# A change to a kernel

A Trainium2 kernel in Tile. Each change is traced through the code before it is run; then its result is given, and at the end why.

## The inputs

From the reference program:

~~~python
D_MODEL = 1024
BATCH = 1
SEQ = 512
DEPTH = 2
CHUNK = 64
N_META = 16
N_HEADS_A = 8
HEAD_DIM = 64
D_A = N_HEADS_A * HEAD_DIM
N_IDX_HEADS = 8
IDX_DIM = HEAD_DIM
TOPK_MAX = 256
POOL_WINDOWS = (2, 4, 8, 16)
N_POOL_GROUPS = len(POOL_WINDOWS)
D_B = D_MODEL // 2
POOL_GROUP_DIM = D_B // N_POOL_GROUPS
Q_BLOCK = 128
ROPE_THETA = 10000.0
EPS = 1e-6
NEG_INF = -1e30
IN_WIDTHS = (D_A, HEAD_DIM, HEAD_DIM, D_A, D_B, D_B, N_IDX_HEADS * IDX_DIM, IDX_DIM, N_IDX_HEADS, 2 * D_MODEL)
D_IN = sum(IN_WIDTHS)
kernel_name = 'hybrid_dsa_pool_gated_block'
_drawn_inputs = setup_inputs
def setup_inputs(seed: int = 0) -> dict:
    key = jax.random.key(seed)
    ks = jax.random.split(key, 12)
    def nrm(k, shape, scale):
        return scale * jax.random.normal(k, shape, jnp.float32)
    return {
        'x': nrm(ks[0], (BATCH, SEQ, D_MODEL), 1.0),
        'meta_tokens': nrm(ks[1], (N_META, D_MODEL), 1.0),
        'norm_gain': 1.0 + nrm(ks[2], (DEPTH, D_MODEL), 0.05),
        'w_in': nrm(ks[3], (DEPTH, D_MODEL, D_IN), D_MODEL ** -0.5),
        'q_norm_gain': 1.0 + nrm(ks[4], (DEPTH, HEAD_DIM), 0.05),
        'k_norm_gain': 1.0 + nrm(ks[5], (DEPTH, HEAD_DIM), 0.05),
        'pool_w': nrm(ks[6], (DEPTH, N_POOL_GROUPS, POOL_GROUP_DIM, POOL_GROUP_DIM), POOL_GROUP_DIM ** -0.5),
        'pool_b': nrm(ks[7], (DEPTH, D_B), 0.02),
        'pool_scale': 1.0 + nrm(ks[8], (DEPTH, D_B), 0.1),
        'w_branch_a': nrm(ks[9], (DEPTH, D_A, D_MODEL), D_A ** -0.5),
        'w_branch_b': nrm(ks[10], (DEPTH, D_B, D_MODEL), D_B ** -0.5),
        'w_out': nrm(ks[11], (DEPTH, D_MODEL, D_MODEL), D_MODEL ** -0.5),
    }
def setup_inputs(seed=0):
    import zlib
    import numpy as np
    out = dict(_drawn_inputs(seed))
    spreads = {}
    factors = {'q_norm_gain': 8.0, 'k_norm_gain': 8.0, 'pool_b': 6.016}
    for name, (base, spread) in spreads.items():
        noise = np.random.default_rng([zlib.crc32(name.encode()), seed]).standard_normal(out[name].shape)
        drawn = base * np.exp(spread * noise) if base else spread * noise
        out[name] = jnp.asarray(drawn.astype(out[name].dtype))
    for name, factor in factors.items():
        out[name] = (out[name] * factor).astype(out[name].dtype)
    return out
~~~

## The kernel

This version passes the check below. Parts that the changes do not touch are left out, as marked.

~~~python
from collections import deque
from contextlib import ExitStack, nullcontext
import concourse.bass as bass
import concourse.tile as tile
from concourse import mybir
from concourse._compat import with_exitstack
F32 = mybir.dt.float32
F32R = mybir.dt.float32r
AF = mybir.ActivationFunctionType
OP = mybir.AluOpType
AX = mybir.AxisListType
D = 1024
KT = D // 128
T = 528
# ... lines 15 to 23 left out
NCOL = 968
LB = 6
PB = 4
# ... lines 27 to 43 left out
class Metered:
    def __init__(self, engine, cost):
        self.engine, self.cost, self.us = engine, cost, 0.0
    def __getattr__(self, name):
        fn = getattr(self.engine, name)
        def call(*a, **k):
            self.us += self.cost(name, *a)
            return fn(*a, **k)
# ... lines 52 to 70 left out
def tile_block(ctx: ExitStack, tc: tile.TileContext, x, meta, w_in, pool_w, w_a, w_b, w_out, rows, hgain, c_tab, out):
    nc = tc.nc
    act, gp = nc.scalar, nc.gpsimd
    pe, dve = Metered(nc.tensor, pe_cost), Metered(nc.vector, dve_cost)
    one = ctx.enter_context(tc.tile_pool(name="one", bufs=1))
    wpool = ctx.enter_context(tc.tile_pool(name="wpool", bufs=2))
    tmp = ctx.enter_context(tc.tile_pool(name="tmp", bufs=2))
    psum = ctx.enter_context(tc.tile_pool(name="psum", bufs=4, space=bass.MemoryType.PSUM))
    ctx.enter_context(tc.manual_schedule(engines={mybir.EngineType.PE, mybir.EngineType.DVE}))
    def f(ap):
        return ap.bitcast(F32)
    BANKS = {"d": 3, "a": 4, "v": 1}
    def bank(tag, dt=F32):
        return psum.tile([128, 512], dt, tag=tag, name=tag, bufs=BANKS[tag])
    def w_rows(w, c0, cols):
        return w.rearrange("(k p) e -> p k e", p=128)[:, :, c0:c0 + cols]
    chunks = []
# ... lines 88 to 99 stand in the diff
        mixed |= set(range(len(chunks), len(chunks) + 8))
        chunks += [[(wi[:, :, c:c + 256], 0)] for c in (*mb, 2760, 3016, 3272, 3528)]
        chunks += [[(w_rows(w_a[l], c, 512), 0)] for c in (0, 512)]
        chunks += [[(w_rows(w_out[l], c, 256), 0)] for c in (0, 256, 512, 768)]
    W = {"load": 0, "prep": 0, "use": 0}
    raws, ready = {}, {}
    def w_place():
        c = W["load"]
        W["load"] += 1
        kt = chunks[c][0][0].shape[1]
        raws[c] = [wpool.tile([128, kt // 2, 2048 // kt], F32, tag="raw", name="raw", bufs=4) for s in range(2)]
        return c
    def w_fetch(c, s):
        kt = chunks[c][0][0].shape[1]
        for src, o in chunks[c]:
            nc.sync.dma_start(raws[c][s][:, :, o:o + src.shape[2]], src[:, s * kt // 2:(s + 1) * kt // 2, :])
    def w_load():
        if W["load"] < len(chunks):
# ... lines 118 to 127 left out
    def w_tile():
        return wpool.tile([128, 1024], F32R, tag="w", name="w", bufs=8)
    def w_prep_enqueue(casts_first=False, after=None):
        c = W["prep"]
        if c >= len(chunks):
            return
        W["prep"] += 1
        kt = chunks[c][0][0].shape[1]
# ... lines 136 to 142 left out
        parts = ready[c] = ([], [])
        def split(which):
            t = w_tile()
            if c in turned:
                parts[which].extend(t.rearrange("p (a k e) -> p k a e", a=2, k=4)[:, k] for k in range(4))
                return t.rearrange("p (a h d) -> p a h d", a=2, d=32)
            t = t.rearrange("p (k e) -> p k e", e=cols)
            parts[which].extend(t[:, k] for k in range(kt // 2))
            return t
        def raw_of(s):
            return raws[c][s].rearrange("p k (h a d) -> p a (k h) d", a=2, d=32) if c in turned else raws[c][s]
        his = {}
        def high(s):
            his[s] = split(0)
            act.copy(his[s], raw_of(s))
# ... lines 158 to 162 left out
        def second():
            low(0)
            high(1)
        def minus(s):
            t = split(1)
            act.activation(t, raws[c][s], AF.Copy, scale=-1.0)
            gp.dma_start(t, raws[c][s], accum_op=OP.add)
        def plus(s):
            t = split(0)
            act.copy(t, raws[c][s])
# ... lines 173 to 175 left out
        def highs():
            with tc.issue_after(after) if after else nullcontext():
# ... lines 178 to 183 left out
        else:
            prep_q.extend((lambda: high(0), second, lambda: low(1)))
    def mixed_prep(c):
# ... lines 187 to 190 left out
        def hi(n):
            t = w_tile().rearrange("p (s k e) -> p s k e", s=2, k=4)
            ops[n] = t
            act.copy(t[:, 0], blk[src[n]])
# ... lines 195 to 200 left out
        def i1():
            lo("a11")
            mix(dve, "a11", "a11", "a21", OP.subtract)
            hi("a12")
        def i2():
            lo("a12")
            blk["s2"] = tmp.tile([128, 544], F32, tag="L", name="s2", bufs=LB)[:, :512].rearrange(
                "p (k e) -> p k e", k=4)
            mix(dve, "s2", "a22", "a11", OP.subtract)
            mix(dve, "a21", "a21", "a22", OP.add)
        def i3():
            hi("s2")
        def i4():
            lo("s2")
            mix(dve, "a12", "a12", "s2", OP.subtract)
# ... lines 216 to 229 left out
        def counted(fn):
            def item():
                fn()
# ... lines 233 to 235 left out
        return [counted(fn) for fn in (i0, i1, i2, i3, i4, i5, i6, i7, i8)]
# ... lines 237 to 250 left out
    def later(fn, n=2):
        pend.append((count[0] + n, fn))
# ... lines 253 to 282 left out
        while spare[0] > 0 and sel:
            before = dve.us
            try:
                next(sel[0])
            except StopIteration:
                sel.popleft()
            spare[0] -= dve.us - before
        seen[1] = dve.us
    def flush():
        while pend:
            pend.popleft()[1]()
    def drain():
        while fill:
            pump()
    consts = one.tile([128, NCOL], F32, name="consts")
# ... lines 298 to 304 stand in the diff
    ones = one.tile([128, 1], F32, name="ones")
    dve.memset(ones, 1.0)
    act.activation(warm, ones, AF.Exp)
    idle = tmp.tile([128, 544], F32R, tag="L", name="idle", bufs=LB)
    gp.memset(f(idle), 0.0)
    gp.tensor_copy(idle[:, :512], f(idle[:, :512]))
    def spin(n):
        ps = bank("d")
        for _ in range(n):
            pe.matmul(ps[:, :512], idle[:, :128], idle[:, :512], start=True, stop=True)
# ... lines 315 to 324 stand in the diff
    dma(gains, bass.AP(tensor=hgain.tensor, offset=hgain.offset + 128, ap=[[0, 128], [64, 2], [1, 64]]))
    for h in range(4):
        dma(gq[32 * h:32 * h + 32].rearrange("p l a -> p (l a)"),
            bass.AP(tensor=hgain.tensor, offset=hgain.offset, ap=[[1, 32], [32, 4]]))
    w_fetch(kv, 1)
    for s in range(2):
        w_fetch(first, s)
    for t in range(2, 4):
        dma(xt[:, t, :], x[0, t * 128:(t + 1) * 128, :])
    ident = consts[:, 0:128]
    rect = consts[:, 128:192].rearrange("p (g c) -> p g c", g=4)
    repl = consts[:16, 192:320]
    hmask = consts[:, 320:328]
    ctab = consts[:, 328:648].rearrange("p (t d) -> p t d", t=5)
    stab = consts[:, 648:968].rearrange("p (t d) -> p t d", t=5)
    identr = one.tile([128, 128], F32R, name="identr")
    act.copy(identr, ident)
# ... lines 342 to 345 left out
    RES = [one.tile([128, KT, T], F32, tag="R", name="res")]
    dram = ctx.enter_context(tc.tile_pool(name="dram", bufs=1, space=bass.MemoryType.DRAM))
    KK = one.tile([128, 2, T], F32R, name="KK")
    KI = {}
    V = one.tile([128, 4, 64], F32, name="V")
    VM = one.tile([16, 64], F32, name="VM")
    wab = one.tile([128, 4, NH], F32, name="wab")
    wsg = one.tile([128, 4, NH], F32, name="wsg")
    CS = one.tile([128, 2, T], F32, name="CS")
    heads4 = one.tile([128, 4], F32, name="heads4")
    alt = one.tile([128, 1], F32, name="alt")
    BV = one.tile([128, 4, 2, 64], F32, name="BV")
    RQ = one.tile([128, 4, NH], F32, name="RQ")
    qm = one.tile([128, NH, 16], F32R, name="qm")
    rqm = one.tile([128, 1], F32, name="rqm")
    NR = one.tile([128, 4, NH], F32, name="NR")
    def small(n, name):
        return tmp.tile([128, n], F32, tag=f"sm{n}", name=name, bufs=6)
    def sheet(n, name):
        if n > HB:
# ... lines 366 to 372 stand in the diff
            gp.memset(alt[32 * h:32 * h + 32], 2.0 * (h % 2) - 1.0)
        for c, tab in enumerate((ctab, stab)):
            for ts_ in ((0, 1, 2), (3, 4)):
                tp = bank("a")
                a = TOK[ts_[0]][0]
                for t in ts_:
                    s, m = TOK[t]
                    for o in (0, 64):
                        pe.matmul(tp[o:o + 64, s - a:s - a + m], tab[:m, t], ident[:m, :m], start=True, stop=True)
                e = s + m
                act.activation(CS[:, c, a:e], tp[:, :e - a], AF.Copy, scale=alt if c else 1.0)
    def inv_rms(o, i, eng=gp):
        half = mhalf[:o.shape[0], :1].to_broadcast(list(o.shape))
        if i is not None:
            eng.tensor_scalar(o, i, EPS, None, op0=OP.add)
        gp.tensor_tensor(o, o, half, op=OP.pow)
    hhi = one.tile([128, KT, T], F32R, name="hhi")
    hlo = one.tile([128, KT, T], F32R, name="hlo")
    H = hhi, hlo
    NF = [None]
    def norm_half(l, hf, rstd, lag=1, pool=(1, 3, 5, 7)):
        a, n = (0, HB) if hf == 0 else (HB, T - HB)
# ... lines 395 to 398 left out
        if hf == 0:
            NF[0] = [one.tile([128, 4, T], F32, tag=tag, name="nf") for tag in ("Ahi", "Alo")]
        nf = [NF[0][k // 4][:, k % 4, a:a + n] for k in range(KT)]
        for k in range(KT + lag):
            if k < KT:
# ... lines 404 to 406 left out
                end = act.copy(hhi[:, k, a:a + n], t)
            if k >= lag:
                j = k - lag
                (gp if j in pool else dve).tensor_sub(hlo[:, j, a:a + n], nf[j], f(hhi[:, j, a:a + n]))
        return end.ins
    def plain_mm(ps, t, k, raw):
        s, m = TOK[t]
        pe.matmul(ps[:m, :KV], NF[0][k // 4][:, k % 4, s:s + m], raw[k // 4][:, k % 4, :KV], start=k == 0,
                  stop=k == KT - 1)
    def plain_trio(raw, mid):
        pss = [bank("v"), bank("d"), bank("d")]
        for k in range(KT):
# ... lines 419 to 421 left out
        for k in range(KT):
            plain_mm(pss[0], 0, k, raw)
        return pss
    def plain_group(t, raw):
        ps = bank("d")
        for k in range(KT):
# ... lines 428 to 431 left out
    def dense(w, mt_, a, n, rhs=H, kt=KT, late=False, turn=False):
        ps = bank("d")
        def part(wk):
            if turn:
                return wk[:, mt_]
            return wk[:, mt_ * 128:(mt_ + 1) * 128]
        steps = [(w[0], r, k) for k in range(kt) for r in rhs] + [(w[1], rhs[0], k) for k in range(kt)]
        if late:
            steps.sort(key=lambda e: e[1] is rhs[1])
        parts = max(n * kt // 1024, 1)
        for e, (ww, r, k) in enumerate(steps):
            pe.matmul(ps[:, :n], part(ww[k]), r[:, k, a:a + n], start=e == 0, stop=e == len(steps) - 1)
            if (e + 1) % (len(steps) // parts) == 0 and e + 1 < len(steps):
                (group_done if (e + 1) * 4 // len(steps) == 2 and parts == 4 else half_done)()
        return ps
    def kv_post(l, t, ps):
        s, m = TOK[t]
        p2 = ps[:m, :256].rearrange("p (g c) -> p g c", g=2)[:, :, 0:64]
        sq = tmp.tile([128, 64], F32, tag="tt", name="sq", bufs=TB)
# ... lines 451 to 454 left out
        t1 = tmp.tile([128, HB], F32, tag="tt", name="t1", bufs=TB)
        t2 = tmp.tile([128, HB], F32, tag="tt", name="t2", bufs=TB)
        v1 = t1[:m, :128].rearrange("p (g d) -> p g d", g=2)
        kg = t2[:m, 128:256].rearrange("p (g d) -> p g d", g=2)
        act.copy(kg[:, 1], p2[:, 1])
        dve.tensor_tensor(kg[:, 0], p2[:, 0], gains[:m, l], op=OP.mult)
        dve.tensor_tensor(t2[:m, :128].rearrange("p (g a d) -> p g a d", g=2, a=2),
                          kg.rearrange("p g (a d) -> p g a d", a=2)[:, :, ::-1, :],
                          stab[:m, t].rearrange("p (a d) -> p a d", a=2)[:, None].to_broadcast([m, 2, 2, 32]), op=OP.mult)
        dve.tensor_tensor(v1, kg, ctab[:m, t, None, :].to_broadcast([m, 2, 64]), op=OP.mult)
        if t:
            act.activation(V[:, t - 1, :], ps[:, 64:128], AF.Copy, scale=0.5)
            act.activation(wab[:, t - 1], ps[:, 192:200], AF.Abs, scale=IDX_SCALE)
            act.activation(wsg[:, t - 1], ps[:, 192:200], AF.Sign, scale=-1.0 if t == 1 else 1.0)
        else:
            act.activation(VM, ps[:m, 64:128], AF.Copy, scale=0.5)
            def meta_values():
                rp = bank("a")
                pe.matmul(rp[:, :64], repl, VM, start=True, stop=True)
                for h in range(NH):
# ... lines 475 to 481 stand in the diff
            dve.tensor_scalar(t1[:m, :64], t1[:m, :64], rk[:m], None, op0=OP.mult)
            act.copy(k4[:, :, 0], b1)
        def third():
            dve.tensor_sub(k4[:, :, 1], b1, f(k4[:, :, 0]))
        def trans():
            tp = bank("a", F32R)
            for j in range(4):
                pe.transpose(tp[:, j * 128:j * 128 + m], ks[:m, j, :], identr[:m, :m])
            t4 = f(tp).rearrange("p (g j c) -> p g j c", g=2, j=2)
            act.copy(KK[:, :, s:s + m], t4[:, 0, :, :m])
            act.copy(KI[0][:, :, s:s + m], t4[:, 1, :, :m])
# ... lines 493 to 506 stand in the diff
                sq[b] = tmp.tile([128, HB], F32, tag="tt", name="sq", bufs=TB)[:, :n]
                act.activation(sq[b], ps[:, :n], AF.Square, scale=HD ** -0.5)
# ... lines 509 to 533 stand in the diff
            sp = bank("a")
            for x_ in range(2):
                o = TOK[1 + 2 * hf + x_][0] - a
                pe.matmul(sp[:, 4 * x_:4 * x_ + 4], sq[0][:, o:o + 128], heads4, start=True, stop=True)
            r = RQ[:, 2 * hf:2 * hf + 2, 4 * g:4 * g + 4]
            dve.tensor_scalar(r, sp[:, :8].rearrange("p (t h) -> p t h", t=2), EPS, None, op0=OP.add)
            gp.tensor_tensor(r, r, mhalf[:, :, None].to_broadcast([128, 2, 4]), op=OP.pow)
            if a == 0:
                qm2 = tmp.tile([128, 4, 16], F32, tag="qm2", name="qm2", bufs=1)
                dve.tensor_tensor(qm2, heads4[:, :, None].to_broadcast([128, 4, 16]),
                                  sq[0][:, None, 0:16].to_broadcast([128, 4, 16]), op=OP.mult)
                def meta_norms():
                    sp = bank("a")
                    o = slice(64 * g, 64 * g + 64)
                    pe.matmul(sp[o, 0:1], qm2.rearrange("p h c -> p (h c)"), ones, start=True, stop=True)
# ... lines 549 to 567 stand in the diff
            group_done()
    SC = {}
    def index_steps(i, g, qS):
        n = NK[i]
        for hh in range(4):
            h = 4 * g + hh
            r = tmp.tile([128, 544], F32, tag="L", name="r", bufs=LB)
            for o, w in KPARTS[i]:
                ps = bank("a")
                pe.matmul(ps[:, :w], qS[:, hh, :], KI[0][:, 0, o:o + w], start=True, stop=False)
                pe.matmul(ps[:, :w], qS[:, hh, :], KI[0][:, 1, o:o + w], start=False, stop=True)
                e = min(w, n - o)
                act.activation(r[:, n - 1::-1] if i == 0 else r[:, o:o + e], ps[:, :e], AF.Relu,
                               scale=wab[:, i, h:h + 1])
            later(lambda h=h, r=r: accumulate(i, h, r), 1)
            yield
    def accumulate(i, h, r):
        n = NK[i]
        if h == 0:
            SC[i] = tmp.tile([128, n], F32, tag=f"sc{i}", name=f"sc{i}", bufs=1)
            dve.tensor_scalar(SC[i], r[:, :n], wsg[:, i, 0:1], 0.0, op0=OP.mult, op1=OP.add)
        else:
            dve.scalar_tensor_tensor(SC[i], r[:, :n], wsg[:, i, h:h + 1], SC[i], op0=OP.mult, op1=OP.add)
        if h == NH - 1:
# ... lines 592 to 595 left out
            if i % 2:
                sel.append(topk_steps([i - 1, i]))
# ... lines 598 to 616 left out
    def attention(ensure):
        st, pvs, pms, turned = {}, {}, {}, []
        def logits(u):
            i, j = divmod(u, 4)
            if j == 0:
                ensure(i)
                pms[i] = tmp.tile([128, NH, 16], F32, tag="pm", name="pm")
                dve.tensor_scalar(NR[:, i], RQ[:, i], -1.0, None, op0=OP.mult)
            st[u] = []
            for hh in range(2):
                h = 2 * j + hh
                qS = QS[i, h // 4][:, h % 4, :]
                for pi, (o, w) in enumerate(KPARTS[i]):
# ... lines 630 to 632 left out
                    st[u].append((hh, pi, o, w, ps))
        def soft(u):
# ... lines 635 to 637 left out
            L = {}
            for hh, pi, o, w, ps in st[u]:
                if pi == 0:
                    L[hh] = tmp.tile([128, 544], F32, tag="L", name="lt", bufs=LB)
                e = min(w, n - o)
                dve.tensor_tensor_reduce(L[hh][:, o:o + e], ps[:, :e], SC[i][:, n - 1::-1] if i == 0 else SC[i][:, o:o + e], 1.0,
                                         3e38 if pi == 0 else mn[:, hh:hh + 1], op0=OP.add, op1=OP.min,
                                         accum_out=mn[:, hh:hh + 1])
            dve.tensor_tensor(mn, mn, RQ[:, i, 2 * j:2 * j + 2], op=OP.mult)
            for hh in range(2):
                h = 2 * j + hh
                act.activation(L[hh][:, :n], L[hh][:, :n], AF.Exp, scale=NR[:, i, h:h + 1], bias=mn[:, hh:hh + 1],
                               accum_out=sm[:, hh:hh + 1])
            st[u] = L, sm
        def scale(u):
            i, j = divmod(u, 4)
            n = NK[i]
            L, sm = st[u]
            rs = small(2, "rs")
            dve.reciprocal(rs, sm)
            for hh in range(2):
                act.activation(L[hh][:, 16:n], L[hh][:, 16:n], AF.Copy, scale=rs[:, hh:hh + 1])
                (gp if j < 3 else dve).tensor_scalar(pms[i][:, 2 * j + hh, :], L[hh][:, 0:16], rs[:, hh:hh + 1], None, op0=OP.mult)
            st[u] = L
        def turn(u):
            i = u // 4
            L = st[u]
            pts = []
            for b0 in range(1, i + 2, 2):
                bs = [b for b in (b0, b0 + 1) if b <= i + 1]
                tp = bank("a")
                for x_, b in enumerate(bs):
                    for p in range(2):
                        c = (2 * x_ + p) * 128
                        pe.transpose(tp[:, c:c + 128], L[p][:, TOK[b][0]:TOK[b][0] + 128], ident)
                pt = ptile("pt")[:, :512].rearrange("p (a c) -> p a c", a=4)
                act.copy(pt[:, :2 * len(bs)], tp[:, :256 * len(bs)].rearrange("p (a c) -> p a c", c=128))
                pts.append((bs, pt))
            st[u] = pts
        def values(u):
# ... lines 678 to 680 left out
            for bs, pt in st.pop(u):
                for x_, b in enumerate(bs):
# ... lines 683 to 685 left out
        def meta_turn(i):
            tp = bank("a")
            pe.transpose(tp[:, :128], pms[i].rearrange("p h c -> p (h c)"), ident)
            pt = tmp.tile([128, 128], F32, tag="ptm", name="ptm", bufs=1)
            act.copy(pt, tp[:, :128])
# ... lines 691 to 695 left out
        def gated(i):
# ... lines 697 to 699 left out
            split_q.append((s, 128))
        for u in range(-1, 17):
# ... lines 702 to 708 left out
            if u >= 1:
                turned.append(u - 1)
                if u % 4 == 0 or (u > 8 and u % 2 == 0):
                    while turned:
                        values(turned.pop(0))
# ... lines 714 to 723 left out
    def meta_attn():
        ps = bank("a")
# ... lines 726 to 731 left out
        lt = tmp.tile([128, 544], F32, tag="L", name="lt", bufs=LB)
# ... lines 733 to 743 left out
        pt = ptile("pt")[:, :128].rearrange("p (a b c) -> p a b c", a=4, b=2)
        act.copy(pt[:16], tp[:16, :128].rearrange("p (a b c) -> p a b c", a=4, b=2))
# ... lines 746 to 752 left out
        split_q.append((0, 16))
        yield
    def sums_of_h(l, s0, n2):
        ts_ = one.tile([128, 2, 2, 4, T // 2], F32R, tag="R", name="hsum")
# ... lines 757 to 760 left out
        def sums(g):
            k = slice(2 * g, 2 * g + 2)
            a0, a1, b0, b1 = nf[0][:, k, c0], nf[0][:, k, c1], nf[1][:, k, c0], nf[1][:, k, c1]
            dve.tensor_tensor(a0, a1, a0, op=OP.subtract)
            dve.tensor_tensor(a1, b1, a1, op=OP.subtract)
            dve.tensor_tensor(b1, b1, a0, op=OP.subtract)
            dma(far[:, 0, g], a0)
            act.copy(ts_[:, 1, 0, k, :n2], a1)
            act.copy(ts_[:, 0, 0, k, :n2], b1)
        def lows(g):
            k = slice(2 * g, 2 * g + 2)
            a1, b0, b1 = nf[0][:, k, c1], nf[1][:, k, c0], nf[1][:, k, c1]
            dve.tensor_tensor(b0, b0, b1, op=OP.subtract)
            dma(far[:, 1, g], b0)
# ... lines 775 to 777 left out
        def fetch(w, g):
            if (w, g) == (0, 1):
                back[w, g] = [(slice(k, k + 1), sheet(n2, "hsheet")[:, None, :n2]) for k in (2, 3)]
            else:
                t = tmp.tile([128, T], F32, tag="B", name="hsheet", bufs=8) if w == 0 else sheet(T, "hsheet")
                back[w, g] = [(slice(2 * g, 2 * g + 2), t[:, :2 * n2].rearrange("p (k c) -> p k c", k=2))]
            for k, t in back[w, g]:
                dma(t, far[:, w, g, k.start - 2 * g:k.stop - 2 * g])
        def high(w, g):
            if w == 0 and not t1_:
                t1_.append(one.tile([128, 2, 4, T // 2], F32R, tag="Alo", name="hsum1"))
            for k, t in back[w, g]:
                act.copy(H[0][:, k, c1] if w else t1_[0][:, 0, k, :n2], t)
# ... lines 791 to 795 left out
        late = deque([lambda: fetch(1, 0), lambda: fetch(1, 1), lambda: high(1, 0), lambda: low(1, 0),
# ... lines 797 to 811 left out
        return early, late, last_sum, operands
    ROLES = [(0, 1, 2), (2, 0, 1), (1, 2, 0)]
    NEEDS = {"a11": 1, "a12": 2, "s2": 4, "s1": 5, "s3": 6, "s4": 7, "a22": 8}
    def mix_gates(zb, ta, s0, n2, operands, splits, alos):
        base = popped[0] - progress[W["use"]]
        for q in range(8):
# ... lines 818 to 824 left out
            def product(ps, name, start):
# ... lines 826 to 828 left out
                for k in range(4):
                    for e, (x, y) in enumerate(((0, 0), (0, 1), (1, 0))):
# ... lines 831 to 837 left out
            def gate(eh, t, src, in_sheet):
                j = 2 * q + eh
                cs = slice(s0 + t * n2, s0 + (t + 1) * n2)
                if q < 4:
                    th = src if in_sheet else sheet(n2, "th")[:, :n2]
                    act.activation(th, src, AF.Tanh, scale=0.5)
                    d = zb[:, j, cs]
                    later(lambda: dve.scalar_tensor_tensor(d, th, 1.0, d, op0=OP.add, op1=OP.mult), 2)
                else:
                    act.activation(ta[j - KT][:, cs], src, AF.Tanh, scale=0.5)
            def total(eh, t, ps, part):
                o = sheet(n2, "c")[:, :n2]
                dve.tensor_tensor(o, ps[:, :n2], part, op=OP.add)
                gate(eh, t, o, True)
            def out(ps, name):
                o = sheet(n2, name)[:, :n2]
                act.copy(o, ps[:, :n2])
                return o
            if q >= 4:
                for j in (2 * q - KT, 2 * q + 1 - KT):
                    ta[j] = tmp.tile([128, T], F32, tag="B", name="ta", bufs=8)
# ... lines 859 to 886 left out
    def x_half(hf, after=None):
        a, n = (0, HB) if hf == 0 else (HB, T - HB)
        ts_ = (0, 1, 2) if hf == 0 else (3, 4)
        for t in ts_:
            s, m = TOK[t]
            src = mt if t == 0 else xt[:, t - 1, :]
            with tc.issue_after(after) if after else nullcontext():
                squared = act.activation(junk[:m], src, AF.Square, scale=D ** -0.5, accum_out=ss0[:m, t:t + 1]).ins
        for c in (slice(0, 2), slice(2, 3)) if hf == 0 else (slice(3, 5),):
            inv_rms(rstd[:, c], ss0[:, c])
        for t in ts_:
            s, m = TOK[t]
            src = mt if t == 0 else xt[:, t - 1, :]
            kk = KT if t == 0 else 4
            for k0 in range(0, KT, kk):
                tp = bank("v" if t == 0 else "a")
                if (t, k0) == (1, 0):
                    spin(2)
                for k in range(kk):
                    c = (k0 + k) * 128
                    pe.transpose(tp[:, k * m:(k + 1) * m], src[:, c:c + 128], ident[:m, :m])
# ... lines 908 to 918 stand in the diff
    for l in range(2):
        full = [(0, 0, HB, 0), (1, HB, T - HB, 0)]
        halves = full if l == 0 else [(1, 16, T - 16, 0)]
        KI[0] = one.tile([128, 2, T], F32R, tag="C", name="KI")
        rate[0] = R_IDX
        def index_queries(hf, g, w, between=None):
            qi = [tmp.tile([128, 4, 128], F32R, tag="B", name="qi", bufs=8) for _ in range(2)]
            query_pair(l, g, hf, w, False, qi, between)
            for x_ in range(2):
                later(lambda x_=x_: fill.append(index_steps(2 * hf + x_, g, qi[x_])), FI - 1)
        kv = W["use"] + 1
        pss = plain_trio(raws[kv], hooks[0])
        if l == 0:
            w_prep_enqueue(True)
        w = chunk()
        W["use"] += 1
        if l == 0:
            x_half(1, halved)
# ... lines 937 to 956 left out
        kept = dram.tile([128, KT, T], F32, name=f"kept{l}")
        def keep(t):
            for k in (2 * t, 2 * t + 1):
                dma(kept[:, k, :], RES[0][:, k, :])
        for hf in range(2):
            index_queries(hf, 1, w, lambda b, hf=hf: keep(2 * hf + b))
        s0, n2 = (0, T // 2) if l == 0 else (16, (T - 16) // 2)
        early, late, last_sum, operands = sums_of_h(l, s0, n2)
        def queries(g):
            w = chunk()
            for hf in range(2):
                dst = [tmp.tile([128, 4, 128], F32R, tag="B", name="qq", bufs=8) for _ in range(2)]
                QS[2 * hf, g], QS[2 * hf + 1, g] = dst
                query_pair(l, g, hf, w, True, dst)
        sb = one.tile([128, 4, T], F32, tag="D", name="silb")
        for c in range(2):
            w = chunk()
            for mi in range(2):
                j = 2 * c + mi
                for hf, a, n, o in halves:
                    ps = dense(w, mi, a, n)
                    th = sheet(n, "th")
                    act.activation(th[:, :n], ps[:, :n], AF.Tanh, scale=0.5)
                    later(lambda th=th, ps=ps, j=j, a=a, n=n: dve.scalar_tensor_tensor(
                        sb[:, j, a:a + n], th[:, :n], 1.0, ps[:, :n], op0=OP.add, op1=OP.mult), 1)
# ... lines 982 to 987 stand in the diff
        mlo = one.tile([128, 4, T], F32R, tag="Alo", name="mlo")
        def finish(j, u, cur):
            dve.scalar_tensor_tensor(cur[:, 16:544], cur[:, 16:544], 1.0 / (2 << j), u[:, 16:544], op0=OP.mult,
                                     op1=OP.subtract)
        def mix(j, u, pj, l=l, pw=pw, sb=sb, mhi=mhi, mlo=mlo, halves=halves):
            b = parT[:, 16 + 4 * l + j:17 + 4 * l + j]
            s = psc[:, 4 * l + j:4 * l + j + 1]
            pss = []
            for hf, a, n, o in halves:
                ps = bank("a")
                pe.matmul(ps[:, :n], pw[:, j, :], pj[:, 16 + a:16 + a + n], start=True, stop=True)
                pss.append(ps)
            def second():
                for (hf, a, n, o), ps in zip(halves, pss):
                    d = sb[:, j, a:a + n]
                    dve.scalar_tensor_tensor(d, ps[:, :n], b, d, op0=OP.add, op1=OP.mult)
                    act.activation(mhi[:, j, a:a + n], d, AF.Copy, scale=s)
            def third():
                for hf, a, n, o in halves:
                    dve.scalar_tensor_tensor(mlo[:, j, a:a + n], sb[:, j, a:a + n], s, f(mhi[:, j, a:a + n]),
                                             op0=OP.mult, op1=OP.subtract)
            later(second, 1)
            later(third, 2)
        drain()
        for c in (1, 0):
            w = chunk()
            for mi in (1, 0):
                j = 2 * c + mi
                u = tmp.tile([128, 544], F32, tag="L", name="u", bufs=LB)
                gp.memset(u[:, 0:16], 0.0)
                for hf, a, n, o in full:
                    ps = dense(w, mi, a, n)
                    act.copy(u[:, 16 + a:16 + a + n], ps[:, :n])
                    group_done()
                cur, other = u, None
                for e in range(j + 1):
                    d = 1 << e
                    lo_ = 2 * d - 1
                    nxt = other if other is not None else tmp.tile([128, 544], F32, tag="L", name="us", bufs=LB)
                    gp.tensor_tensor(nxt[:, lo_:544], cur[:, lo_:544], cur[:, lo_ - d:544 - d], op=OP.add)
                    other = cur if cur is not u else None
                    cur = nxt
# ... lines 1030 to 1038 stand in the diff
            w = chunk()
            for mi in range(2):
                j = 2 * c + mi
                for hf, a, n, o in halves:
                    ps = dense(w, mi, a, n)
                    th = sheet(n, "th")
                    act.activation(th[:, :n], ps[:, :n], AF.Tanh, scale=0.5)
# ... lines 1046 to 1052 stand in the diff
                    try:
                        next(sel[0])
                    except StopIteration:
                        sel.popleft()
# ... lines 1057 to 1062 stand in the diff
            late.popleft()()
        late.appendleft(lambda: None)
        for c in range(2):
            w = chunk()
            if c == 1:
                hold[0] = 5
            for mi in range(4):
                j = 4 * c + mi
                for hf, a, n, o in halves:
                    ps = dense(w, mi, a, n, (mhi, mlo), 4)
                    act.copy(zb[:, j, a:a + n], ps[:, :n])
                    if late and (l == 1 or hf):
                        late.popleft()()
                    group_done() if hf else half_done()
        hold[0] = 10 ** 6
        last_sum()
        ahi = one.tile([128, 4, T], F32R, tag="Ahi", name="ahi")
        alo = one.tile([128, 4, T], F32R, tag="Alo", name="alo")
        alo_q = []
        def splits():
            while split_q:
                a, n = split_q.pop(0)
                act.copy(ahi[:, :, a:a + n], sa[:, :, a:a + n])
                alo_q.append((a, n))
# ... lines 1087 to 1090 left out
        mix_gates(zb, ta, s0, n2, operands, splits, alos)
# ... lines 1092 to 1095 left out
        for c in range(2):
            w = chunk()
            for mi in range(4):
                j = 4 * c + mi
                for hf, a, n, o in (halves if l == 0 else [(0, 16, HB - 16, 0), (1, HB, T - HB, 0)]):
                    ps = dense(w, mi, a, n, (ahi, alo), 4, True)
                    d = ta[j][:, a:a + n]
                    dve.scalar_tensor_tensor(d, d, 1.0, ps[:, :n], op0=OP.add, op1=OP.mult)
                    dve.tensor_add(d, d, zb[:, j, a:a + n])
                    act.copy(hhi[:, j, a:a + n], d)
                    if j < KT - 1:
                        gp.tensor_sub(hlo[:, j, a:a + n], d, f(hhi[:, j, a:a + n]))
                    else:
                        dve.tensor_sub(hlo[:, j, a:a + n], d, f(hhi[:, j, a:a + n]))
                    if hf:
                        group_done()
                if c == 0:
                    if mi == 0:
                        RES[0] = one.tile([128, KT, T], F32, tag="R", name="res")
                    for k in (2 * mi, 2 * mi + 1):
                        dma(RES[0][:, k, :], kept[:, k, :])
        if l == 0:
            sq = tmp.tile([128, 544], F32, tag="L", name="sqs", bufs=LB)
            mm = one.tile([128, 5], F32, name="msq")
# ... lines 1120 to 1126 stand in the diff
                        act.activation(sq[:, a:a + n], d, AF.Square, scale=D ** -0.5)
                    elif j < KT - 1:
                        t = tmp.tile([128, HB], F32, tag="tt", name="tq", bufs=TB)
                        act.activation(t[:, :n], d, AF.Square, scale=D ** -0.5)
                        gp.tensor_tensor(sq[:, a:a + n], sq[:, a:a + n], t[:, :n], op=OP.add)
                    else:
                        t = last[hf] = tmp.tile([128, HB], F32, tag="tt", name="tl", bufs=TB)
                        act.activation(t[:, :n], d, AF.Square, scale=D ** -0.5)
                    group_done()
            last = {}
            def stats(hf):
                sp = bank("a")
                for t in ((0, 1, 2) if hf == 0 else (3, 4)):
                    s, m = TOK[t]
                    o = s - hf * HB
# ... lines 1142 to 1144 left out
                for m, cc in ((16, slice(0, 1)), (128, slice(1, 3))) if hf == 0 else ((128, c),):
                    dve.tensor_scalar(mm[:m, cc], sp[:m, cc], EPS, None, op0=OP.add)
                inv_rms(mm[:, c], None)
            for c in range(2):
                w = chunk()
                for mi in range(2):
                    out_group(w, mi, 2 * c + mi, halves)
# ... lines 1152 to 1154 left out
            for hs in (halves[:1], halves[1:]):
                for c, w in ((2, w2), (3, w3)):
                    for mi in range(2):
                        out_group(w, mi, 2 * c + mi, hs)
                    if c == 2 and hs[0][0] == 1:
                        w_prep_enqueue()
                if hs[0][0] == 0:
                    later(lambda: stats(0), 1)
                    later(lambda: norm_half(1, 0, mm, LAG2), 2)
            hooks = {0: lambda: stats(1), 1: lambda: norm_half(1, 1, mm, LAG3)}
        else:
            for c in range(4):
                w = chunk()
                for t in range(1, 5):
                    s, m = TOK[t]
                    hf = 0 if t <= 2 else 1
                    o = s - hf * HB
                    tp = bank("a")
                    for b in range(2):
                        pe.transpose(tp[:, b * 128:(b + 1) * 128], RES[0][:, 2 * c + b, s:s + 128], ident)
# ... lines 1175 to 1184 stand in the diff
                    group_done()
_INS = ['x', 'meta_tokens', 'w_in', 'pool_w', 'w_branch_a', 'w_branch_b', 'w_out']
_OUT = (1, 512, 1024)
_INV_FREQ = [
    0x3f800000, 0x3f3ff911, 0x3f0ff59a, 0x3ed7e89b, 0x3ea1e89b, 0x3e72d423, 0x3e361887, 0x3e088d77,
    0x3dcccccd, 0x3d99940d, 0x3d6655c2, 0x3d2cba15, 0x3d0186e3, 0x3cc2434f, 0x3c91ad39, 0x3c5a7bf2,
    0x3c23d70a, 0x3bf5b9b0, 0x3bb8449c, 0x3b8a2e77, 0x3b4f3e38, 0x3b1b690d, 0x3ae91528, 0x3aaec98e,
    0x3a83126f, 0x3a44948c, 0x3a136a16, 0x39dd1725, 0x39a5cb60, 0x3978a815, 0x393a7753, 0x390bd472]
def _tables():
    import numpy as np
    inv = np.array(_INV_FREQ, np.uint32).view(np.float32)
    ang = (np.arange(T, dtype=np.float32)[:, None] * inv[None, :]).astype(np.float64)
    cos, sin = np.cos(ang), np.sin(ang)
    c = np.concatenate([cos, cos], axis=1)
    s = np.concatenate([-sin, sin], axis=1)
# ... lines 1200 to 1206 left out
    for t, (a, n) in enumerate(TOK):
# ... lines 1208 to 1210 left out
def kernel(**inputs):
# ... lines 1212 to 1220 left out
    for name, a in given:
        arrays[f"in_{name}_dram"] = a
        args.append(nc.dram_tensor(f"in_{name}_dram", a.shape, mybir.dt.from_np(a.dtype), kind="ExternalInput").ap())
    args.append(nc.dram_tensor("out_0_dram", _OUT, F32, kind="ExternalOutput").ap())
# ... lines 1225 to 1228 left out
~~~

## The check

Each version is built for the chip and then run in the instruction-level simulator with its race detector on. The run must end, and the outputs must be finite and agree with the reference within bounds. A version can fail by a data race, a semaphore race, a deadlock, NaN or inf, wrong values, a read of memory that it has not written, or a refusal by the build. The simulator fills memory that was never written with NaN and refuses most reads of bytes that still belong to an earlier tile. Tile gives a tile its slot at its first write; tiles of one tag take their slots in the order in which the code first writes them, while other ready work may be reordered; a deadlock over slots is found when the kernel is built.

## Change 1, to the kernel above

~~~diff
--- before.py
+++ after.py
@@ -88,12 +88,12 @@
     mixed, by_dma, plain, turned = set(), set(), set(), set()
     for l in range(2):
         wi = w_rows(w_in[l], 0, w_in.shape[2])
-        turned |= {len(chunks) + i for i in (0, 2, 7, 10)}
+        turned |= {len(chunks) + i for i in (0, 2, 5, 8)}
         chunks.append([(wi[:, :, 2176:2432], 0)])
         plain.add(len(chunks))
         chunks.append([(wi[:, :, 512:640], 0), (wi[:, :, 2688:2816], 128)])
         mb = [3784, 4040, 4296, 4552]
-        order = [2432, 1664, 1920, 1408, 1152, 0, 640, 896, 256]
+        order = [2432, 1664, 1920, 0, 1408, 1152, 256, 640, 896]
         chunks += [[(wi[:, :, c:c + 256], 0)] for c in order]
         chunks += [[(w_rows(w_b[l], c, 512), 0)] for c in (0, 512)]
         by_dma |= set(range(len(chunks) - 10, len(chunks))) - turned
@@ -298,7 +298,11 @@
     par = one.tile([32, 128], F32, name="par")
     start = one.tile([128, 2, D], F32, tag="D", name="start")
     junk, mt = start[:, 0, :], start[:16, 1, :]
-    act.dma_start(consts[:, :128], c_tab[:, :128])
+    dma = nc.sync.dma_start
+    xt = one.tile([128, 4, D], F32, tag="C", name="xt")
+    dma(consts[:, :128], c_tab[:, :128])
+    dma(xt[:, 0, :], x[0, 0:128, :])
+    dma(xt[:, 1, :], x[0, 128:256, :])
     act.dma_start(mt, meta)
     act.dma_start(par, rows)
     warm = one.tile([128, 1], F32, name="warm")
@@ -315,10 +319,6 @@
     spin(W0)
     gains = one.tile([128, 2, 64], F32, name="gains")
     gq = one.tile([128, 2, 2], F32, name="gq")
-    xt = one.tile([128, 4, D], F32, tag="C", name="xt")
-    dma = nc.sync.dma_start
-    dma(xt[:, 0, :], x[0, 0:128, :])
-    dma(xt[:, 1, :], x[0, 128:256, :])
     first, kv = w_place(), w_place()
     w_fetch(kv, 0)
     dma(consts[:, 128:], c_tab[:, 128:])
@@ -366,7 +366,7 @@
             return tmp.tile([128, 544], F32, tag="L", name=name, bufs=LB)
         return tmp.tile([128, HB], F32, tag="tt", name=name, bufs=TB)
     def ptile(name, dt=F32):
-        return tmp.tile([128, 512], dt, tag="P", name=name, bufs=PB)
+        return tmp.tile([128, 544], dt, tag="P", name=name, bufs=PB)
     def turned_tables():
         dve.tensor_tensor(heads4, hmask[:, ::2], hmask[:, 1::2], op=OP.add)
         for h in range(4):
@@ -475,7 +475,7 @@
                     dve.tensor_scalar(BV[:, h // 2, h % 2, :], rp[:, :64], hmask[:, h:h + 1], None, op0=OP.mult)
             later(meta_values, 3)
         gp.tensor_tensor(t1[:m, :128], t1[:m, :128], t2[:m, :128], op=OP.add)
-        ks = ptile("ks", F32R)[:, :512].rearrange("p (j c) -> p j c", j=4)
+        ks = tmp.tile([128, 544], F32R, tag="L", name="ks", bufs=LB)[:, :512].rearrange("p (j c) -> p j c", j=4)
         k4 = ks[:m].rearrange("p (g a) (b d) -> p g a b d", g=2, b=2)
         b1 = v1[:, :, None, :].to_broadcast([m, 2, 2, 64])
         def second():
@@ -493,14 +493,15 @@
         later(second, 1)
         later(third, 2)
         later(trans, 4)
+    fetched = [None]
     def query_pair(l, g, hf, w, normed, dst, between=None):
         a, n = (HB, T - HB) if hf else (0, HB) if normed and l == 0 else (16, HB - 16)
         M, sq = [None, None], [None, None]
         via = dram.tile([128, 4, n], F32, name=f"via{l}{g}{hf}{int(normed)}")
         rows_of = via.rearrange("(s a d) h t -> s h d a t", s=2, a=2)
         def first(b, ps):
-            m = M[b] = tmp.tile([128, 544], F32, tag="L", name="turned", bufs=LB)[:, :2 * n].rearrange(
-                "p (c n) -> p c n", c=2)
+            M[b] = ptile("turned", F32R)[:, :2 * n].rearrange("p (c n) -> p c n", c=2)
+            m = f(M[b])
             p2 = ps[:, None, :n].to_broadcast([128, 2, n])
             if normed:
                 dve.scalar_tensor_tensor(m, p2, gq[:, l, b:b + 1], CS[:, :, a:a + n], op0=OP.mult, op1=OP.mult)
@@ -509,25 +510,21 @@
             else:
                 dve.tensor_tensor(m, p2, CS[:, :, a:a + n], op=OP.mult)
             if b:
-                gp.tensor_tensor(M[0][:, 0], M[0][:, 0], m[:, 1], op=OP.subtract)
-                gp.tensor_tensor(M[0][:, 1], M[0][:, 1], m[:, 0], op=OP.add)
-        parts = []
-        def part(name):
-            if 2 * n > 512:
-                return tmp.tile([128, 544], F32R, tag="L", name=name, bufs=LB)
-            return ptile(name, F32R)
+                v = f(M[0])
+                with tc.issue_after(fetched[0]) if fetched[0] else nullcontext():
+                    gp.tensor_tensor(v[:, 0], v[:, 0], m[:, 1], op=OP.subtract)
+                    gp.tensor_tensor(v[:, 1], v[:, 1], m[:, 0], op=OP.add)
+        def write(s):
+            for h in range(4):
+                dma(rows_of[s, h], f(M[1 - s][32 * h:32 * h + 32]))
         def second():
-            t = part("qhi")[:, :2 * n].rearrange("p (c n) -> p c n", c=2)
-            parts.append(t)
-            act.copy(t, M[0])
+            act.copy(M[1], f(M[0]))
+            write(0)
             if normed:
                 dve.tensor_add(sq[0], sq[0], sq[1])
         def third():
-            t = part("qlo")[:, :2 * n].rearrange("p (c n) -> p c n", c=2)
-            for h in range(4):
-                dma(rows_of[0, h], f(parts[0][32 * h:32 * h + 32]))
-            dve.tensor_sub(t, M[0], f(parts[0]))
-            parts.append(t)
+            dve.tensor_sub(M[0], f(M[0]), f(M[1]))
+            write(1)
             if normed:
                 norms()
         def norms():
@@ -549,19 +546,16 @@
                     dve.tensor_scalar(rqm[o], sp[o, 0:1], EPS, None, op0=OP.add)
                 later(meta_norms, 1)
         def fourth():
-            for h in range(4):
-                dma(rows_of[1, h], f(parts[1][32 * h:32 * h + 32]))
-        def fifth():
             todo = [(dst[x_], TOK[1 + 2 * hf + x_][0] - a, 128) for x_ in range(2)]
             if a == 0:
                 todo.append((qm[:, 4 * g:4 * g + 4], 0, 16))
             for d, o, m in todo:
-                gp.dma_start(d, via[:, :, o:o + m])
+                fetched[0] = gp.dma_start(d, via[:, :, o:o + m]).ins
         for b in range(2):
             ps = dense(w, b, a, n, turn=True)
             later(lambda b=b, ps=ps: first(b, ps), 1)
             if b:
-                for k, fn in enumerate((second, third, fourth, fifth)):
+                for k, fn in enumerate((second, third, fourth)):
                     later(fn, 2 + k)
             if between:
                 between(b)
@@ -908,11 +902,11 @@
                 with tc.issue_after(squared):
                     (act.copy if (t, k0) in ((2, 0), (3, 4), (4, 4)) else dve.tensor_copy)(
                         RES[0][:, k0:k0 + kk, s:s + m], tp[:, :kk * m].rearrange("p (k c) -> p k c", k=kk))
+    x_half(0)
     tp = bank("d")
     pe.transpose(tp[:, :32], par, ident[:32, :32])
     dve.tensor_copy(parT, tp[:, :32])
     dve.tensor_scalar(psc, parT[:, 24:32], 0.5, None, op0=OP.mult)
-    x_half(0)
     halved = norm_half(0, 0, rstd, KT, ())
     gp.tensor_scalar(gains, gains, -0.125, None, op0=OP.mult)
     hooks = {0: lambda: None}
@@ -982,6 +976,7 @@
                     group_done()
                     if hf and early:
                         early.popleft()()
+        queries(0)
         pw = tmp.tile([128, 4, 128], F32, tag="B", name="pw", bufs=8)
         nc.sync.dma_start(pw, pool_w[l].rearrange("g c d -> c g d"))
         mhi = one.tile([128, 4, T], F32R, tag="Ahi", name="mhi")
@@ -1030,9 +1025,8 @@
                 gp.tensor_tensor(cur[:, 16:32], cur[:, 16:32], rect[:, j, :], op=OP.mult)
                 later(lambda j=j, u=u, cur=cur: finish(j, u, cur), UF + j // 2)
                 later(lambda j=j, u=u, cur=cur: mix(j, u, cur), UF + 1 + j // 2)
-        zb = one.tile([128, KT, T], F32, tag="C", name="zb")
         ta = {}
-        queries(0)
+        queries(1)
         sa = one.tile([128, 4, T], F32, tag="D", name="sila")
         SIL["a"] = sa
         for c in range(2):
@@ -1046,7 +1040,6 @@
                     later(lambda th=th, ps=ps, j=j, a=a, n=n: dve.scalar_tensor_tensor(
                         sa[:, j, a:a + n], th[:, :n], 1.0, ps[:, :n], op0=OP.add, op1=OP.mult), 1)
                     group_done()
-        queries(1)
         def attend():
             def ensure(i):
                 while len(sel) > (1 if i < 2 else 0):
@@ -1057,6 +1050,7 @@
             yield from attention(ensure)
             if l == 0:
                 yield from meta_attn()
+        zb = one.tile([128, KT, T], F32, tag="C", name="zb")
         fill.append(attend())
         rate[0] = R_ATT[l]
         for _ in range(2):
@@ -1120,7 +1114,7 @@
             dve.memset(mm, 1.0)
             def out_group(w, mi, j, halves):
                 for hf, a, n, o in halves:
-                    ps = dense(w, mi, a, n)
+                    ps = dense(w, mi, a, n, late=j == hf == 0)
                     d = RES[0][:, j, a:a + n]
                     dve.scalar_tensor_tensor(d, ps[:, :n], 0.5, d, op0=OP.mult, op1=OP.add)
                     if j == 0:
@@ -1175,10 +1169,12 @@
                     rt = tmp.tile([128, HB], F32, tag="tt", name="rt", bufs=TB)
                     act.copy(rt[:, :256], tp[:, :256])
                     ps = bank("d")
-                    for k in range(KT):
-                        for jj, (h, ww) in enumerate(((hhi, w[0]), (hhi, w[1]), (hlo, w[0]))):
-                            pe.matmul(ps[:, :256], h[:, k, s:s + m], ww[k], start=k == 0 and jj == 0,
-                                      stop=k == KT - 1 and jj == 2)
+                    steps = [(jj, k) for k in range(KT) for jj in range(3)]
+                    if c == 0 and t == 1:
+                        steps.sort(key=lambda e: e[0] == 2)
+                    for e, (jj, k) in enumerate(steps):
+                        h, ww = ((hhi, w[0]), (hhi, w[1]), (hlo, w[0]))[jj]
+                        pe.matmul(ps[:, :256], h[:, k, s:s + m], ww[k], start=e == 0, stop=e == len(steps) - 1)
                     ot = tmp.tile([128, HB], F32, tag="tt", name="ot", bufs=TB)
                     dve.scalar_tensor_tensor(ot[:, :256], ps[:, :256], 0.5, rt[:, :256], op0=OP.mult, op1=OP.add)
                     nc.sync.dma_start(out[0, s - 16:s + 112, c * 256:(c + 1) * 256], ot[:, :256])
~~~

### Trace

1. The diff in order.
 - Chunk list: `turned` becomes {0,2,5,8}; `order` is permuted.
 - Start: `xt` (tag C) and its first two loads move up, and `consts[:, :128]` goes from the Activation queue to the sync queue.
 - `ptile` (tag P, PB=4) grows from 512 to 544 columns.
 - `ks` moves from P to L (LB=6).
 - `query_pair`: `M` moves from L to P as F32R, the split is done in place, writes to `via` come sooner, `fifth` goes, and `fetched` orders two Pool ops.
 - `x_half(0)` now precedes the `par` transpose.
 - `queries(0)` moves before `drain()` and the pool chunks; `queries(1)` moves before the `sa` chunks; `zb` (tag C) is named later.
 - `out_group` passes `late`; the last projection sorts its steps.

2. Do the weights still meet their users? The layer's list is 0:2176, 1:kv, 2:2432, 3:1664, 4:1920, 5:0, 6:1408, 7:1152, 8:256, 9:640, 10:896. From the widths, queries occupy 0..511, index queries 2176..2687, the A gate 640..1151, and the B parts 1152..2175. `turned` therefore names 2176, 2432, 0 and 256, exactly the four used by `query_pair` with `turn=True`. Consumption is now silb (1664, 1920), queries(0) (0), pool `for c in (1, 0)` (1408, 1152), queries(1) (256), sila (640, 896): position for position the same. `by_dma` spans 3..12 of a layer less 5 and 8, so no turned chunk enters it.

3. Start. `dma` is bound before its first use. `xt` is loaded before the transposes, and `RES[0]` is not touched by the move. `x_half(0)` needs `ident`, `mt` and `xt`, not `parT` or `psc`. The `par` transpose takes a "d" bank and the vector copy frees it. Closed.

4. In-place split: is any half of `M` overwritten too soon? `first(1)` reads `m[:, 1]` and `m[:, 0]` of M[1] into M[0] on Pool. Then `act.copy(M[1], f(M[0]))` overwrites M[1]; this is a write after a read of the same tile and is tracked. M[1] is the rounded high part. `dve.tensor_sub(M[0], f(M[0]), f(M[1]))` leaves the low part in M[0], with equal patterns for input and output. `write(0)` sends M[1] and `write(1)` sends M[0], so `rows_of[0]` is high and `rows_of[1]` low, as before. The sync DMAs read F32 views into an F32 DRAM tile, so nothing casts; the cast to F32R stays in `gp.dma_start`, where the Trainium skill's DMA page allows it. `sq` comes from `ps`, not from `M`.

5. Shapes. For hf 0, normed, layer 0, n = HB = 272 (16+128+128), so 2n = 544 fills the new P tile exactly. Otherwise n = 256, or 256 from HB-16. `pt` users slice `:512` and `:128`. Growth of P is 4 × 32 × 4 = 512 bytes per partition; the total cannot be formed.

6. Does the P ring deadlock? Let a pair's b=1 dense be at count N. Its third runs at N+3. The pair two later has b=0 at N+3, so its `first(0)` writes M at N+4. Four slots hold two pairs, and the older pair's vector subtraction stands earlier in vector order. The newer write only waits for the DMAs that follow it. No cycle.

7. `ks` in L. It is first written in `second` (+1) and last read in `trans` (+4), so about three live at a time. Six slots also carry `idle` early. `M` no longer uses L before the index `r` tiles. It fits.

8. `issue_after(fetched[0])`: can it close a cycle through tag B? It holds the two Pool ops behind an earlier fetch, which needs its `dst` slot. The eight `qi` tiles fill B. The first query pair's Pool ops follow the last `qi` fetch, which fits in eight. For the second query pair, `first(1)` is due at N+3 while the previous `fourth` is due at N+4, so by due counts it also follows a `qi` fetch. The lines that pop `pend` are left out. If `fourth` were taken first, the Pool ops would need some `qi` released, and the group-0 index steps that read them were queued many groups before, during the g=1 index queries and silb. Nothing printed closes a loop.

9. B after the drain. `pw`, four qq and four more qq compete; hsheet and `ta` come later in tag B. All index matmuls are in tensor order by `drain()`, so every `qi` is freed. Eight qq plus pw make nine, so the last fetch waits for `pw`, read by mixes set `UF + 1 + j // 2` after the pool groups. Do those mixes need that fetch? They need `cur` in L, `pw` and "a" banks, none of it from the last fetch. Its reader is attention with i = 3, later in tensor order. Closed.

10. `H` for the moved queries: `late` rewrites `H[0][:, k, c1]` only with w=1. Its pops come after sila, so both queries calls still read the original halves. `RQ`, `qm` and `qm2` are ordered by tile tracking.

11. `zb` takes tag C after `KI`. Its first write is `act.copy(zb[:, j, ...])` in the w_b chunks, after `drain()` has placed every KI matmul. Nothing printed reads `zb` before its new line.

12. Sorted sums. `late=j == hf == 0` orders hhi steps before hlo; start is e==0 and stop the last, in one bank. In the last projection, `e[0] == 2` puts the 8 hlo terms last of 24, with the same operand pairs. Only the order of additions changes.

13. Weighing. Weights, halves, shapes and initialisation all match. The riskiest new access is the early qq fetch into tag B with the Pool edge. It is closed by the index steps queued ahead plus `drain()`, apart from the unseen pend and rate lines. The forecast is a pass, with a slot deadlock as the residual risk.

Verdict before the run: it passes the check (chance of passing: 82 in 100).

### Result

The version passed the check. It also gave the right result on a Trainium2 chip.

## Why change 1 passed

A near version deadlocked:

~~~text
DeadlockException: Deadlock detected!
Tile res_4498 (needed by I-4499, InstDMACopy from kernel.py::1110) is waiting for a slot of tag 'R' of pool 'one' (bufs=1); all of that tag's slots are held by hsum_837.
Tile w_2063 (needed by I-2064, InstTensorCopy from kernel.py::157) is waiting for a slot of tag 'w' (without tag= or offset=, a tile's tag is its name) of pool 'wpool' (bufs=8); all of that tag's slots are held by w_1724, w_1763, w_1810, w_1852, w_1904, w_1948, w_1985, w_2025.
Tile sila_1867 (needed by I-1903, InstTensorScalarPtr from kernel.py::51) is waiting for a slot of tag 'D' of pool 'one' (bufs=1); all of that tag's slots are held by silb_839.
[cut]
~~~

From that version to this one:

~~~diff
--- before.py
+++ after.py
@@ -89,10 +89,10 @@
     for l in range(2):
         wi = w_rows(w_in[l], 0, w_in.shape[2])
-        turned |= {len(chunks) + i for i in (0, 2, 5, 10)}
+        turned |= {len(chunks) + i for i in (0, 2, 5, 8)}
         chunks.append([(wi[:, :, 2176:2432], 0)])
         plain.add(len(chunks))
         chunks.append([(wi[:, :, 512:640], 0), (wi[:, :, 2688:2816], 128)])
         mb = [3784, 4040, 4296, 4552]
-        order = [2432, 1664, 1920, 0, 1408, 1152, 640, 896, 256]
+        order = [2432, 1664, 1920, 0, 1408, 1152, 256, 640, 896]
         chunks += [[(wi[:, :, c:c + 256], 0)] for c in order]
         chunks += [[(w_rows(w_b[l], c, 512), 0)] for c in (0, 512)]
@@ -1027,4 +1027,5 @@
                 later(lambda j=j, u=u, cur=cur: mix(j, u, cur), UF + 1 + j // 2)
         ta = {}
+        queries(1)
         sa = one.tile([128, 4, T], F32, tag="D", name="sila")
         SIL["a"] = sa
@@ -1040,5 +1041,4 @@
                         sa[:, j, a:a + n], th[:, :n], 1.0, ps[:, :n], op0=OP.add, op1=OP.mult), 1)
                     group_done()
-        queries(1)
         def attend():
             def ensure(i):
~~~

The tightest place is tag "D" of pool `one`, with one slot: `sila` takes it from `silb`. The mixes read `sb` on the Vector engine in `second` and `third`. Under the `later` counts, if C is the count after the last pool group (j = 0), `mix` falls due at C + UF + 1 and `third` at C + UF + 3.

In the near version the `sa` chunks follow at once. The first write of `sila` is set with `later(..., 1)`, so in layer 0 it is due at C + 1, ahead of those reads in the fixed vector order. The write waits for `silb`'s slot, and the reads that would free it stand behind the write. This matches the message: `sila_1867`, needed by an InstTensorScalarPtr (I-1903), waits while `silb_839` holds the slot. The waits on `w` and `R` are likely backed up behind it; the message is cut and names no reader.

In this version `queries(1)` stands before `sa`. Its two halves of two products add four groups, so in layer 0 the write is due at C + 5 (in layer 1 `dense` calls `group_done` once inside the 512-column product, which adds one in both versions). The starting kernel had `queries(0)` there, with the same distance. The values of UF and the popping lines are left out, so the exact margin rests on the two runs. The chunk order and `turned` moved along, so `queries(1)` still takes chunk 256.

The trace in hindsight. The forecast was right, but the trace missed the real risk: no step looks at tag "D", where `sila` waits for `silb`. Step 9 came nearest. It ran the mixes against `pw` in tag B, but not against the vector write of `sila`. Step 2's mapping of chunks to users is right; the move of `queries(1)` needs it so that each call still takes its own weights. 

Step 8 rested on unseen pacing ("queued many groups before"), and the trace said that the pend lines were left out. The result settles that doubt: the build found no slot deadlock through tag B or the `fetched` edge. It also settles the in-place split, the larger `ptile` and the new place of `zb`, in the simulator and, by its own run, in the chip's results.

To carry over. When deferred work reads a single-slot tile and blocks of groups are reordered, count the groups up to the next tile's first write on the same in-order engine, and check that the old tile's last deferred read is issued first.
